# A change to a kernel

A Trainium2 kernel in raw Bass. Each change is traced through the code before it is run; then its result is given, and at the end why.

## The inputs

From the reference program:

~~~python
D_MODEL = 1024
BATCH = 1
SEQ = 256
DEPTH = 2
GRID_W = 64
CTX_LEN = 256
HEAD_DIM = 64
NA_HEADS = D_MODEL // (2 * HEAD_DIM)
GQA_HEADS = D_MODEL // (2 * HEAD_DIM)
GQA_KV_HEADS = GQA_HEADS // 4
GQA_GROUP = GQA_HEADS // GQA_KV_HEADS
NA_WIDTH = NA_HEADS * HEAD_DIM
GQA_WIDTH = GQA_HEADS * HEAD_DIM
GQA_KV_WIDTH = GQA_KV_HEADS * HEAD_DIM
MIX_WIDTH = NA_WIDTH + GQA_WIDTH
IN_WIDTH = 3 * NA_WIDTH + GQA_WIDTH + 2 * GQA_KV_WIDTH
IN_SPLITS = (NA_WIDTH, 2 * NA_WIDTH, 3 * NA_WIDTH, 3 * NA_WIDTH + GQA_WIDTH,
             3 * NA_WIDTH + GQA_WIDTH + GQA_KV_WIDTH)
NA_WIN_H = 8
NA_WIN_W = 16
RPB_H = 2 * NA_WIN_H - 1
RPB_W = 2 * NA_WIN_W - 1
D_FF = 2816
N_MOD = 9
Q_BLOCK = 128
ROPE_THETA = 10000.0
EPS = 1e-6
NEG_INF = -1e30
kernel_name = 'hybrid_na_gqa_macaron_dit'
_drawn_inputs = setup_inputs
def setup_inputs(seed: int = 0) -> dict:
    key = jax.random.key(seed)
    ks = jax.random.split(key, 24)
    f32 = jnp.float32
    def nrm(k, shape, s):
        return jax.random.normal(k, shape, f32) * s
    def gain(k, shape):
        return 1.0 + 0.05 * jax.random.normal(k, shape, f32)
    return {
        'x': nrm(ks[0], (BATCH, SEQ, D_MODEL), 1.0),
        'c': nrm(ks[1], (BATCH, D_MODEL), 1.0),
        'ctx': nrm(ks[2], (BATCH, CTX_LEN, D_MODEL), 1.0),
        'c_ctx': nrm(ks[3], (D_MODEL,), 1.0),
        'w_mod': nrm(ks[4], (DEPTH, D_MODEL, N_MOD * D_MODEL), 0.5 * D_MODEL ** -0.5),
        'b_mod': nrm(ks[5], (DEPTH, N_MOD * D_MODEL), 0.01),
        'norm_ffn1': gain(ks[6], (DEPTH, D_MODEL)),
        'ffn1_w13': nrm(ks[7], (DEPTH, D_MODEL, 2 * D_FF), D_MODEL ** -0.5),
        'ffn1_w2': nrm(ks[8], (DEPTH, D_FF, D_MODEL), D_FF ** -0.5),
        'norm_mix': gain(ks[9], (DEPTH, D_MODEL)),
        'w_in': nrm(ks[10], (DEPTH, D_MODEL, IN_WIDTH), D_MODEL ** -0.5),
        'na_rpb': nrm(ks[11], (DEPTH, NA_HEADS, RPB_H, RPB_W), 0.1),
        'gqa_q_norm': gain(ks[12], (DEPTH, HEAD_DIM)),
        'gqa_k_norm': gain(ks[13], (DEPTH, HEAD_DIM)),
        'out_norm_a': gain(ks[14], (DEPTH, NA_WIDTH)),
        'out_norm_b': gain(ks[15], (DEPTH, GQA_WIDTH)),
        'w_out': nrm(ks[16], (DEPTH, MIX_WIDTH, D_MODEL), MIX_WIDTH ** -0.5),
        'norm_ffn2': gain(ks[17], (DEPTH, D_MODEL)),
        'ffn2_w13': nrm(ks[18], (DEPTH, D_MODEL, 2 * D_FF), D_MODEL ** -0.5),
        'ffn2_w2': nrm(ks[19], (DEPTH, D_FF, D_MODEL), D_FF ** -0.5),
        'norm_f': gain(ks[20], (D_MODEL,)),
    }
def setup_inputs(seed=0):
    import zlib
    import numpy as np
    out = dict(_drawn_inputs(seed))
    spreads = {}
    factors = {'norm_ffn1': 5.451,
     'norm_mix': 3.332,
     'na_rpb': 8.0,
     'gqa_q_norm': 8.0,
     'gqa_k_norm': 8.0,
     'out_norm_a': 3.628,
     'out_norm_b': 3.476,
     'norm_ffn2': 5.781}
    for name, (base, spread) in spreads.items():
        noise = np.random.default_rng([zlib.crc32(name.encode()), seed]).standard_normal(out[name].shape)
        drawn = base * np.exp(spread * noise) if base else spread * noise
        out[name] = jnp.asarray(drawn.astype(out[name].dtype))
    for name, factor in factors.items():
        out[name] = (out[name] * factor).astype(out[name].dtype)
    return out
~~~

## The kernel

This version passes the check below. Parts that the changes do not touch are left out, as marked.

~~~python
from contextlib import ExitStack
import numpy as np
import concourse.bass as bass
from concourse import mybir
F32 = mybir.dt.float32
F32R = mybir.dt.float32r
ACT = mybir.ActivationFunctionType
ALU = mybir.AluOpType
P = 128
D = 1024
KT = D // P
DEPTH = 2
LAT = 256
TOK = 512
# ... lines 15 to 20 left out
FF = 2816
N_MOD = 9
# ... lines 23 to 25 left out
UW = 256
IN_W = 2304
QB_COL = 1536
CHUNKS = (4, 4, 3)
W2_UNITS = D // UW
FFN_UNITS = 2 * sum(CHUNKS) + W2_UNITS * len(CHUNKS)
IN_UNITS = IN_W // UW
OUT_UNITS = D // UW
LAYER_UNITS = 2 * FFN_UNITS + IN_UNITS + OUT_UNITS
UNITS = DEPTH * LAYER_UNITS
# ... lines 36 to 49 stand in the diff
    return layer * LAYER_UNITS + FFN_UNITS
def out_unit(layer):
    return in_unit(layer) + IN_UNITS
def x_before(layer, stage):
# ... lines 54 to 58 left out
def build(nc, xT, ctxT, vecs, bmod, consts, w_mod, w13_1, w2_1, w_in, rpb, w_out, w13_2, w2_2, outT):
    ctx = ExitStack()
    with ctx:
        def sem(name):
            return ctx.enter_context(nc.semaphore(name))
        at = [16512]
        def place(name, shape, dt, where=None):
            size = -(-4 * int(np.prod(shape[1:])) // 32) * 32
            if where is None:
                where = at[0]
                at[0] += size
            return nc.alloc_sbuf_tensor_at(name, shape, dt, offset=where)
        x = place("x", [P, KT, TOK], F32)
        h_hi_at = at[0]
        h_hi = place("h_hi", [P, KT, TOK], F32R)
        h_lo_at = at[0]
        h_lo = place("h_lo", [P, KT, TOK], F32R)
        o = place("o", [P, 4, D], F32, h_hi_at)
        y_out = place("y_out", [P, KT, LAT], F32, h_hi_at)
        bias = place("bias", [P, 2, HEADS, ROWS, GRID_W], F32, h_lo_at)
        hid_hi = place("hid_hi", [P, 8, TOK], F32R)
        hid_lo = place("hid_lo", [P, 8, TOK], F32R)
        raw = [place(f"raw{s}", [P, KT, UW], F32) for s in range(2)]
        mraw = [place(f"mraw{s}", [P, KT, UW], F32) for s in range(2)]
        whi = [place(f"whi{s}", [P, KT, UW], F32R) for s in range(2)]
        wlo = [place(f"wlo{s}", [P, KT, UW], F32R) for s in range(2)]
        k_hi = place("k_hi", [P, 5, TOK], F32R)
        k_lo = place("k_lo", [P, 5, TOK], F32R)
        v_hi = place("v_hi", [P, 4, 640], F32R)
        v_lo = place("v_lo", [P, 4, 640], F32R)
        scr_at = at[0]
        scr = [place(f"scr{i}", [P, TOK], F32) for i in range(6)]
        pt_hi = [place(f"pt_hi{i}", [P, 4, P], F32R, scr_at + (2 + i) * 4 * TOK) for i in range(2)]
        pt_lo = [place(f"pt_lo{i}", [P, 4, P], F32R, scr_at + (4 + i) * 4 * TOK) for i in range(2)]
        cst = place("cst", [P, C_COLS], F32)
        ones = place("ones", [P, P], F32)
        vec = place("vec", [P, DEPTH, V_COLS], F32)
        bm = place("bm", [P, DEPTH * 72], F32)
        mod = place("mod", [P, DEPTH * 72, 2], F32)
# ... lines 98 to 103 stand in the diff
        linv = place("linv", [P, 64], F32)
        oss = place("oss", [P, 8], F32)
        flag = place("flag", [P, 1], F32)
        assert at[0] <= nc.sbuf_usable_end, at[0]
# ... lines 108 to 112 left out
        bank = [ctx.enter_context(nc.psum_tensor(f"bank{b}", [P, TOK], F32)) for b in range(8)]
        const_in, x_in, bias_in, stored = sem("const_in"), sem("x_in"), sem("bias_in"), sem("stored")
        raw_in = [sem(f"raw_in{s}") for s in range(2)]
        w_hi = [sem(f"w_hi{s}") for s in range(2)]
        split = [sem(f"split{s}") for s in range(2)]
# ... lines 118 to 125 stand in the diff
        t_done, hf_done, hhi_done, h_done = (sem(n) for n in ("t_done", "hf_done", "hhi_done", "h_done"))
        qsq, qss_mm, qsd, qn_done, rot_mm, rope_done, q_hi_done, qk_done = (
            sem(n) for n in ("qsq", "qss_mm", "qsd", "qn_done", "rot_mm", "rope_done", "q_hi_done", "qk_done"))
        pj_hi, pj_done = sem("pj_hi"), sem("pj_done")
        bias_done, s_mm, nm_done, exp_done = (sem(n) for n in ("bias_done", "s_mm", "nm_done", "exp_done"))
        t_mm, pthi_done, ptlo_done, o_mm, o_done = (sem(n) for n in ("t_mm", "pthi_done", "ptlo_done", "o_mm", "o_done"))
        oss_done, orstd_done, onorm_done, yt_mm, y_hi_done, y_done = (
            sem(n) for n in ("oss_done", "orstd_done", "onorm_done", "yt_mm", "y_hi_done", "y_done"))
        f_done, g_masked = sem("f_done"), sem("g_masked")
        def tokens(layer, stage):
            return TOK if layer < DEPTH - 1 or stage < 2 else LAT
# ... lines 137 to 144 stand in the diff
            return 16 * (u // 2 + 1 + extra)
        def plain_tile(j, t, q_dst, k_dst, v_dst, b, Tq):
            if j < 5:
                return q_dst[:, 2 * (j - 3) + t, 0:Tq], bank[b + t][:, 0:Tq]
            if j < 7:
                return k_dst[:, 2 * (j - 5) + t, :], bank[b + t][:, :]
            c = (j - 7) * UW
            return v_dst[:, 2 * t:2 * t + 2, c:c + UW], bank[b + t][:, :].rearrange("p (a n) -> p a n", n=UW)
        block = ctx.enter_context(nc.Block())
        @block.sync
        def _(sp):
            sp.dma_start(x[:, :, 0:LAT], xT.rearrange("(k p) t -> p k t", p=P)).then_inc(x_in, 16)
            sp.dma_start(x[:, :, LAT:TOK], ctxT.rearrange("(k p) t -> p k t", p=P)).then_inc(x_in, 16)
            sp.dma_start(vec[:, :, :], vecs).then_inc(const_in, 16)
            sp.dma_start(bm[:, :], bmod).then_inc(const_in, 16)
            sp.dma_start(cst[:, :], consts).then_inc(const_in, 16)
            def load_unit(slot, gen, src):
# ... lines 162 to 196 stand in the diff
                win = w_in[layer].rearrange("(k p) n -> p k n", p=P)
                u = in_unit(layer)
                for j in range(2):
                    s = u % 2
                    if u >= 2:
                        sp.wait_ge(split[s], u // 2)
                    for t in range(2):
                        for g in range(2):
                            c = QB_COL + HD * (2 * j + t + 4 * g)
                            to = t * P + g * HD
                            sp.dma_start(raw[s][:, :, to:to + HD], win[:, :, c:c + HD]).then_inc(raw_in[s], 16)
                    u += 1
                for c in (2048, 0, 256, 512, 768, 1024, 1280):
                    load_unit(u % 2, u // 2, win[:, :, c:c + UW])
                    u += 1
# ... lines 212 to 217 stand in the diff
                for qr in range(ROWS):
                    for kr in range(ROWS):
                        src = bass.AP(tensor=rpb.tensor,
                                      offset=layer * HEADS * RPB_H * RPB_W + (kr - qr + 7) * RPB_W - (GRID_W - WIN_W),
# ... lines 222 to 232 stand in the diff
                ffn(layer, True)
            sp.wait_ge(f_done, KT)
            sp.dma_start(outT.rearrange("(k p) t -> p k t", p=P), y_out[:, :, :]).then_inc(stored, 16)
            sp.wait_ge(stored, 16)
        @block.scalar
        def _(act):
            def hi_split(u, i=0):
# ... lines 240 to 242 left out
                act.wait_ge(raw_in[s], arrivals(u) + i * 16)
                act.activation(whi[s][:, :, :], raw[s][:, :, :], ACT.Copy).then_inc(w_hi[s], 1)
            def squares(n, kts):
                T = norm_tok[n]
                for kt in kts:
# ... lines 248 to 251 left out
            def norm(n, shift):
                T = norm_tok[n]
                act.wait_ge(ssq_mm, n + 1)
                act.activation(scr[3][:, 0:T], bank[4][:, 0:T], ACT.Sqrt, bias=eps[:, 0:1],
                               scale=1.0 / D).then_inc(sd_done, 1)
                for kt in range(KT):
                    act.wait_ge(t_done, KT * n + kt + 1)
                    if n == len(norm_tok) - 1:
# ... lines 260 to 262 left out
                        continue
                    if kt >= 2:
                        act.wait_ge(h_done, KT * n + kt - 1)
                    for c in range(T // LAT):
                        sl = slice(c * LAT, (c + 1) * LAT)
                        act.activation(scr[4 + kt % 2][:, sl], scr[kt % 2][:, sl], ACT.Identity,
                                       scale=amul[:, kt, c:c + 1],
                                       bias=mod[:, 8 * shift + kt, c:c + 1]).then_inc(hf_done, 1)
            def ffn(layer, second):
                T = tokens(layer, 2 * second)
                u = ffn_unit(layer, second)
                tile = HTILES * (2 * layer + second)
                xb = x_before(layer, 2 * second)
                for chunk, n in enumerate(CHUNKS):
                    with act.Fori(0, n) as i:
                        hi_split(u + 2, i)
                        for t in range(2):
# ... lines 280 to 283 left out
                            act.activation(scr[t][:, 0:T], bank[2 + t][:, 0:T], ACT.Silu).then_inc(silu_done, 1)
                            act.wait_ge(prod_done, i * 2 + (TOKENS2 + tile + t + 1))
                            act.activation(hid_hi[:, bass.ds(i * 2 + t, 1), 0:T],
# ... lines 287 to 291 left out
                    for j in range(W2_UNITS):
                        update(u, j, xb, layer, 1 + 2 * second + layer * 3 if chunk == 2 else None)
                        u += 1
                    xb += KT
            def update(u, j, xb, layer, n):
                last = j == W2_UNITS - 1
                if not (last and n is not None) and u + 2 < UNITS:
                    hi_split(u + 2)
                if n is not None:
# ... lines 301 to 303 left out
                    if last and u + 2 < UNITS:
                        hi_split(u + 2)
            def mixer(layer):
                u = in_unit(layer)
# ... lines 308 to 311 left out
                def take(n):
                    T = chain_tok(n)
                    b = (0, 1, 2, 3, 0)[n]
                    if n >= 2:
                        act.wait_ge(qk_done, cb + n - 1)
                    uu = u + (0, 0, 1, 1, 2)[n]
                    if n % 2 == 0:
                        act.wait_ge(half_mm, uu + 1)
                    else:
                        act.wait_ge(unit_mm[uu % 2], uu // 2 + 1)
                    act.activation(scr[n % 2][:, 0:T], bank[b][:, 0:T], ACT.Copy).then_inc(achain, 1)
                    act.activation(scr[2 + n % 2][:, 0:T], bank[b][:, 0:T], ACT.Square).then_inc(qsq, 1)
                def deviation(n):
                    T = chain_tok(n)
                    act.wait_ge(qss_mm, cb + n + 1)
                    act.activation(scr[2 + n % 2][:, 0:T], bank[4 + n % 2][:, 0:T], ACT.Sqrt,
                                   bias=eps[:, 0:1], scale=1.0 / HD).then_inc(qsd, 1)
                def chain_hi(n):
                    T = chain_tok(n)
# ... lines 331 to 339 left out
                take(0)
                take(1)
# ... lines 342 to 347 left out
                take(2)
                take(3)
# ... lines 350 to 354 left out
                take(4)
                plain(2, 1, v_hi[:, :, 512:640], bank[1][:, :].rearrange("p (a n) -> p a n", n=P))
                plain(3, 0, hid_hi[:, 0, 0:Tq], bank[2][:, 0:Tq])
                deviation(4)
                plain(3, 1, hid_hi[:, 1, 0:Tq], bank[3][:, 0:Tq])
                hi_split(u + 5)
                chain_hi(4)
                for j in range(4, IN_UNITS):
# ... lines 363 to 368 left out
                for i in range(len(work) + 1):
                    if i < len(work):
# ... lines 371 to 375 left out
                        act.activation(scr[i % 2][:, 0:N], bank[i % 2][:, 0:N], ACT.Exp,
                                       bias=nmax[:, i:i + 1], scale=-1.0,
                                       accum_out=lsum[:, i:i + 1]).then_inc(exp_done, 1)
                    if i >= 1:
# ... lines 380 to 385 left out
                        act.activation(pt_hi[k % 2][:, 0:kk, :],
                                       bank[2 + k % 2][:, 0:kk * P].rearrange("p (a n) -> p a n", n=P),
# ... lines 388 to 390 left out
                oss0 = sum(2 * tokens(i, 2) // P for i in range(layer))
# ... lines 392 to 401 left out
                for ct in range(KT):
                    n = KT * layer + ct
                    act.wait_ge(yt_mm, n + 1)
                    act.activation(hid_hi[:, ct, 0:Tq], bank[ct % 4][:, 0:Tq], ACT.Copy,
                                   scale=vec[:, layer, V_GO + ct:V_GO + ct + 1]).then_inc(y_hi_done, 1)
                uo = out_unit(layer)
                xb = x_before(layer, 1)
                for j in range(OUT_UNITS):
                    update(uo + j, j, xb, layer, 3 * layer + 2)
            act.wait_ge(const_in, 48)
            act.activation(cs[:, :, :], vec[:, 0, V_C:V_C + 16].rearrange("p (k c) -> p k c", c=2),
# ... lines 413 to 427 left out
        def _(dve):
# ... lines 429 to 433 left out
            def lo_split(u, i=0):
                s = u % 2
                dve.wait_ge(w_hi[s], u // 2 + 1 + i)
                dve.tensor_tensor(wlo[s][:, :, :], raw[s][:, :, :], whi[s][:, :, :].bitcast(F32),
                                  ALU.subtract).then_inc(split[s], 1)
            def add_squares(n, kts):
                T = norm_tok[n]
                for kt in kts:
                    if kt == 0:
                        continue
                    dve.wait_ge(sq_done, KT * n + kt + 1)
                    if kt >= 2:
# ... lines 446 to 459 stand in the diff
                link(dve.scalar_tensor_tensor(
                    out=amul[:, :, :], in0=mod[:, c:c + 8, :], scalar=1.0,
                    in1=vec[:, layer, col:col + 8].unsqueeze(2).broadcast_to([P, 8, 2]),
                    op0=ALU.add, op1=ALU.mult))
            def prepare_gate(layer, chunk, factor):
                dve.wait_ge(mod_done, 4 * (9 * layer + chunk + 1))
                c = 8 * (9 * layer + chunk)
                link(dve.tensor_scalar(gate[:, :, :], mod[:, c:c + 8, :], factor, None, ALU.mult))
            def norm(n):
                T = norm_tok[n]
# ... lines 470 to 472 left out
                for kt in range(KT + 1):
                    if kt < KT:
# ... lines 475 to 479 left out
                        dve.tensor_tensor(scr[kt % 2][:, 0:T], x[:, kt, 0:T], scr[3][:, 0:T],
                                          ALU.mult).then_inc(t_done, 1)
# ... lines 482 to 485 left out
                                          ALU.subtract).then_inc(h_done, 1)
            def ffn(layer, second):
                T = tokens(layer, 2 * second)
# ... lines 489 to 502 stand in the diff
                                              ALU.mult).then_inc(prod_done, 1)
                            dve.wait_ge(hhid_done, i * 2 + (tile + t + 1))
                            one = "p (a t) -> p a t"
                            dve.tensor_tensor(hid_lo[:, bass.ds(i * 2 + t, 1), 0:T],
# ... lines 507 to 521 stand in the diff
                for t in range(2):
                    if t == 0:
                        dve.wait_ge(half_mm, u + 1)
                    else:
                        dve.wait_ge(unit_mm[u % 2], u // 2 + 1)
                    kt = 2 * j + t
                    for c in range(T // LAT):
                        sl = slice(c * LAT, (c + 1) * LAT)
                        ins = dve.scalar_tensor_tensor(out=x[:, kt, sl], in0=bank[banks[t]][:, sl],
                                                       scalar=gate[:, kt, c:c + 1], in1=x[:, kt, sl],
                                                       op0=ALU.mult, op1=ALU.add)
                    ins.then_inc(x_done, 1)
                last = j == W2_UNITS - 1
                if not (last and n is not None) and u + 2 < UNITS:
                    lo_split(u + 2)
                if n is not None:
                    add_squares(n, [2 * j, 2 * j + 1])
                    if last and u + 2 < UNITS:
                        lo_split(u + 2)
            def mixer(layer):
                u = in_unit(layer)
# ... lines 543 to 547 left out
                def head_norm(n):
                    T = chain_tok(n)
                    col = V_KN if n == 4 else V_QN
                    dve.wait_ge(qsd, cb + n + 1)
                    link(dve.reciprocal(scr[2 + n % 2][:, 0:T], scr[2 + n % 2][:, 0:T]))
                    dve.scalar_tensor_tensor(out=scr[n % 2][:, 0:T], in0=scr[n % 2][:, 0:T],
                                             scalar=vec[:, layer, col:col + 1], in1=scr[2 + n % 2][:, 0:T],
                                             op0=ALU.mult, op1=ALU.mult).then_inc(qn_done, 1)
                def rope(n):
                    q, tmp = scr[n % 2][:, 0:LAT], scr[2 + n % 2][:, 0:LAT]
                    dve.wait_ge(rot_mm, cb + n + 1)
                    dve.tensor_tensor(tmp, bank[6 + n % 2][:, 0:LAT], sinv, ALU.mult)
                    link(dve.tensor_tensor(q, q, cosv, ALU.mult))
                    dve.tensor_tensor(q, q, tmp, ALU.add).then_inc(rope_done, 1)
                def chain_lo(n):
                    T = chain_tok(n)
# ... lines 564 to 570 left out
                def plain_of(j, t):
                    b = 2 * (j % 2)
                    hi, src = plain_tile(j, t, hid_hi, k_hi, v_hi, b, Tq)
                    lo, _ = plain_tile(j, t, hid_lo, k_lo, v_lo, b, Tq)
# ... lines 575 to 590 left out
                plain(v_hi[:, :, 512:640], v_lo[:, :, 512:640], bank[1][:, :].rearrange("p (a n) -> p a n", n=P))
                plain(hid_hi[:, 0, 0:Tq], hid_lo[:, 0, 0:Tq], bank[2][:, 0:Tq])
                head_norm(4)
                plain(hid_hi[:, 1, 0:Tq], hid_lo[:, 1, 0:Tq], bank[3][:, 0:Tq])
                lo_split(u + 5)
                rope(4)
                chain_lo(4)
                for j in range(4, IN_UNITS):
                    plain_of(j, 0)
                    plain_of(j, 1)
# ... lines 601 to 607 stand in the diff
                        n = i0 + i
                        N = TOK if tt < 2 else TOK - LAT
                        dve.wait_ge(s_mm, n + 1)
                        S = bank[i % 2]
                        if not grouped and tt < 2:
                            dve.wait_ge(bias_done, layer + 1)
                            link(dve.scalar_tensor_tensor(
                                out=S[:, 0:LAT].rearrange("p (a b) -> p a b", a=ROWS), in0=bias[:, tt, hd, :, ::-1],
                                scalar=1.0 / SCALE, in1=S[:, 0:LAT].rearrange("p (a b) -> p a b", a=ROWS), op0=ALU.mult, op1=ALU.add))
                        dve.tensor_scalar(S[:, 0:N], S[:, 0:N], -SCALE, None, ALU.mult, ALU.min,
                                          accum_out=nmax[:, i:i + 1]).then_inc(nm_done, 1)
                    if 1 <= i <= len(work):
# ... lines 620 to 622 left out
                        dve.tensor_tensor(pt_lo[k % 2][:, 0:kk, :],
                                          bank[2 + k % 2][:, 0:kk * P].rearrange("p (a n) -> p a n", n=P),
                                          pt_hi[k % 2][:, 0:kk, :].bitcast(F32), ALU.subtract).then_inc(ptlo_done, 1)
                    if i >= 2:
                        k = i - 2
                        grouped, tt, hd = work[k]
                        link(dve.reciprocal(linv[:, k:k + 1], lsum[:, k:k + 1]))
                        dve.wait_ge(o_mm, i0 + k + 1)
# ... lines 631 to 639 stand in the diff
                    link(dve.reciprocal(oss[:, 4 * g:4 * g + tts], oss[:, 4 * g:4 * g + tts]))
                for g in (1, 0):
                    for tt in range(tts):
                        dve.tensor_scalar(o[:, tt, 512 * g:512 * (g + 1)], o[:, tt, 512 * g:512 * (g + 1)],
                                          oss[:, 4 * g + tt:4 * g + tt + 1], None, ALU.mult).then_inc(onorm_done, 1)
                for ct in range(KT):
                    dve.wait_ge(y_hi_done, KT * layer + ct + 1)
                    dve.scalar_tensor_tensor(out=hid_lo[:, ct, 0:Tq], in0=bank[ct % 4][:, 0:Tq],
                                             scalar=vec[:, layer, V_GO + ct:V_GO + ct + 1],
                                             in1=hid_hi[:, ct, 0:Tq].bitcast(F32),
                                             op0=ALU.mult, op1=ALU.subtract).then_inc(y_done, 1)
# ... lines 651 to 657 stand in the diff
            dve.memset(nmax[:, :], 0.0).then_inc(prod_done, TOKENS2)
# ... lines 659 to 669 stand in the diff
                norm(3 * layer + 1)
                mixer(layer)
                prepare(layer, V_N2, 6)
                norm(3 * layer + 2)
# ... lines 674 to 678 left out
        def _(pool):
            def norm(n):
                T = norm_tok[n]
# ... lines 682 to 684 left out
            def mask(layer):
                pool.wait_ge(bias_in, 16 * ROWS * ROWS * (layer + 1))
                masks = 0
                for lo, sign, base in ((WIN_W, -1, GRID_W - 1 + WIN_W // 2), (0, 1, WIN_W // 2 - GRID_W)):
                    for qt in range(2):
                        for p0 in (0, GRID_W):
                            v = bias[p0:p0 + GRID_W, qt].rearrange("p h r c -> p (h r) c")[:, :, lo:lo + GRID_W - WIN_W]
                            pool.affine_select(out=v, in_=v, compare_op=ALU.is_ge, fill=-1e30,
                                               base=base + sign * lo,
# ... lines 694 to 706 left out
        def _(pe):
            def product(out, terms, waits=None):
                n, of = terms
                for kt in range(n):
                    if waits is not None:
                        pe.wait_ge(waits[0], waits[1] + kt + 1)
                    a_hi, a_lo, b_hi, b_lo = of(kt)
                    pe.matmul(out, a_hi, b_hi, start=kt == 0, stop=False)
                    pe.matmul(out, a_hi, b_lo, start=False, stop=False)
                    mm = pe.matmul(out, a_lo, b_hi, start=False, stop=kt == n - 1)
                return mm
# ... lines 718 to 733 stand in the diff
                pe.matmul(bank[4][:, 0:T], ones[:, :], scr[2][:, 0:T], start=True, stop=True).then_inc(ssq_mm, 1)
            def ffn(layer, second):
                T = tokens(layer, 2 * second)
                n_norm = 3 * layer + 2 * second
# ... lines 738 to 749 stand in the diff
                            if j == 1 and xb > 0:
                                pe.wait_ge(x_done, xb)
                            for t in range(2):
                                pe.wait_ge((prod_done, silu_done)[j], i * 2 + (tile + t + 1))
# ... lines 754 to 761 stand in the diff
                        b = 4 if j % 2 == 0 else 2
                        for t in range(2):
                            if j >= 2:
                                pe.wait_ge(x_done, xb + 2 * (j - 2) + t + 1)
                            elif j == 0 and xb > 0:
                                pe.wait_ge(x_done, xb)
# ... lines 768 to 773 stand in the diff
            def mixer(layer):
                u0 = in_unit(layer)
                Tq = tokens(layer, 2)
                cb, pb = CHAINS * layer, PLAIN * layer
                xb = x_before(layer, 1)
                def tile_of(j, t):
# ... lines 780 to 786 left out
                    elif j == 2 and t == 0:
                        pe.wait_ge(qsq, cb + 1)
                    elif j == 2:
                        pe.wait_ge(qsq, cb + 2)
                    elif j == 3:
                        pe.wait_ge(qsq, cb + 3 + t)
                    elif j == 4 and t == 0:
                        pe.wait_ge(qsq, cb + 5)
                    elif j == 4:
                        pe.wait_ge(pj_done, pb + 1)
                    elif j >= 5:
                        pe.wait_ge(pj_done, pb + 2 * (j - 5) + t + 2)
                    wait = (h_done, KT * (3 * layer + 1)) if j == 0 and t == 0 else None
                    if j >= 7 or (j, t) == (2, 1):
                        c0, width, tts = (P, P, range(4)) if j == 2 else (0, UW, range(2 * t, 2 * t + 2))
                        for a, tt in enumerate(tts):
                            tk = slice(tt * P, (tt + 1) * P)
                            mm = product(bank[b][:, a * width:(a + 1) * width],
                                         (KT, lambda kt: (h_hi[:, kt, tk], h_lo[:, kt, tk],
                                                          whi[s][:, kt, c0:c0 + width], wlo[s][:, kt, c0:c0 + width])))
                    else:
                        T = Tq if j < 5 and j != 2 else TOK
                        mm = product(bank[b][:, 0:T], weights(s, t * P, P, h_hi, h_lo, T), wait)
                    mm.then_inc(half_mm if t == 0 else unit_mm[s], 1)
                def head_sums(n):
                    T = TOK if n == 4 else Tq
                    pe.wait_ge(qsq, cb + n + 1)
                    pe.matmul(bank[4 + n % 2][:, 0:T], blk, scr[2 + n % 2][:, 0:T], start=True,
                              stop=True).then_inc(qss_mm, 1)
                def rotate(n):
                    pe.wait_ge(qn_done, cb + n + 1)
                    pe.matmul(bank[6 + n % 2][:, 0:LAT], rot, scr[n % 2][:, 0:LAT], start=True,
# ... lines 819 to 837 left out
                for j in range(4, IN_UNITS):
                    tile_of(j, 0)
                    tile_of(j, 1)
                work = items(layer)
# ... lines 842 to 848 stand in the diff
                        half = HD * (hd // 4 if grouped else hd % 2)
                        qt = 4 + hd % 4 if grouped else hd // 2
                        kt = 4 if grouped else hd // 2
                        ks = slice(0, TOK) if tt < 2 else slice(LAT, TOK)
                        N = ks.stop - ks.start
                        pp = slice(half, half + HD)
                        tk = slice(tt * P, (tt + 1) * P)
                        if i >= 2:
                            pe.wait_ge(exp_done, i0 + i - 1)
                        product(bank[i % 2][:, 0:N],
                                (1, lambda _: (hid_hi[pp, qt, tk], hid_lo[pp, qt, tk], k_hi[pp, kt, ks], k_lo[pp, kt, ks]))
                                ).then_inc(s_mm, 1)
                    if 1 <= i <= len(work):
# ... lines 862 to 866 left out
                        for a in range(kk):
                            mm = pe.transpose(bank[2 + k % 2][:, a * P:(a + 1) * P], scr[k % 2][:, a * P:(a + 1) * P], ident)
                        mm.then_inc(t_mm, 1)
                    if i >= 2:
# ... lines 871 to 874 left out
                        pe.wait_ge(ptlo_done, i0 + k + 1)
                        if k >= 2:
                            pe.wait_ge(o_done, i0 + k - 1)
                        product(bank[4 + k % 2][:, 0:HD],
# ... lines 879 to 887 stand in the diff
                    ct = (c + 4) % KT
                    ct = c
                    if c >= 4:
                        pe.wait_ge(y_done, KT * layer + c - 3)
                    pe.wait_ge(onorm_done, n_on + 2 * tts)
                    for tt in range(tts):
                        mm = pe.transpose(bank[c % 4][:, tt * P:(tt + 1) * P], o[:, tt, ct * P:(ct + 1) * P], ident)
                    mm.then_inc(yt_mm, 1)
                for j in range(OUT_UNITS):
                    u = out_unit(layer) + j
                    s = u % 2
                    pe.wait_ge(split[s], u // 2 + 1)
                    b = 4 if j % 2 == 0 else 6
# ... lines 901 to 911 stand in the diff
            mod_unit(1)
# ... lines 913 to 918 stand in the diff
                mixer(layer)
                stats(3 * layer + 2)
                ffn(layer, True)
                stats(3 * layer + 3)
def _constants():
# ... lines 924 to 927 left out
    for m in range(P):
        first = m % 32 < 16
        c[m + 16 if first else m - 16, C_ROT + m] = -1.0 if first else 1.0
# ... lines 931 to 939 left out
def kernel(x, c, ctx, c_ctx, w_mod, b_mod, norm_ffn1, ffn1_w13, ffn1_w2, norm_mix, w_in, na_rpb,
           gqa_q_norm, gqa_k_norm, out_norm_a, out_norm_b, w_out, norm_ffn2, ffn2_w13, ffn2_w2, norm_f):
# ... lines 942 to 946 left out
    for i in range(DEPTH):
        cond = np.stack([columns(c), columns(c_ctx)], axis=2).reshape(P, 2 * KT)
        head = [np.concatenate([g[i], g[i]]).reshape(P, 1) for g in (np.asarray(gqa_q_norm), np.asarray(gqa_k_norm))]
        per_layer.append(np.concatenate(
            [columns(norm_ffn1[i]), columns(norm_mix[i]), columns(norm_ffn2[i]), columns(out_norm_a[i]),
             columns(out_norm_b[i]), *head, columns(norm_f), cond], axis=1))
    arrays = {
# ... lines 954 to 956 left out
        "w_out": w_out, "ffn2_w13": ffn2_w13, "ffn2_w2": ffn2_w2,
# ... lines 958 to 961 left out
    out = nc.dram_tensor("outT", (D, LAT), F32, kind="ExternalOutput").ap()
    build(nc, *args, out)
    r = run_bass_kernel_spmd(nc, [arrays], core_ids=[0])
    return np.ascontiguousarray(r.results[0]["outT"].T).reshape(1, LAT, D)
~~~

## The check

Each version is built for the chip and then run in the instruction-level simulator with its race detector on. The run must end, and the outputs must be finite and agree with the reference within bounds. A version can fail by a data race, a semaphore race, a deadlock, NaN or inf, wrong values, a read of memory that it has not written, or a refusal by the build. The simulator fills memory that was never written with NaN and refuses most reads of bytes that still belong to an earlier tile.

## Change 1, to the kernel above

~~~diff
--- before.py
+++ after.py
@@ -36,14 +36,37 @@
 HTILES = FF // P
 X_PER_FFN = KT * len(CHUNKS)
 MODS = DEPTH * N_MOD * D // UW
-MODS_FIRST = 2 * D // UW
-MODS_FFN = 2 * sum(CHUNKS)
-MOD_ATT0 = MODS_FIRST + MODS_FFN
+MODS_FIRST = 10
 CHAINS = 5
 PLAIN = 13
 V_N1, V_NMIX, V_N2, V_GO, V_QN, V_KN, V_NF, V_C, V_COLS = 0, 8, 16, 24, 32, 33, 34, 42, 58
 C_ID, C_BLK, C_ROT, C_COS, C_SIN, C_COLS = 0, 128, 256, 384, 640, 896
 TOKENS2 = 2
+MODS_BESIDE_W2 = (4, 4, 2)
+def mod_plan():
+    plan, used = {}, [[], []]
+    def take(place, slots):
+        plan[place] = []
+        for s in slots:
+            m = len(used[0]) + len(used[1])
+            if m < MODS:
+                plan[place].append((m, s, len(used[s]), used[s][-1] if used[s] else None))
+                used[s].append(m)
+    take("first", [m % 2 for m in range(MODS_FIRST)])
+    take("before pairs", [0])
+    for layer, second in ((0, False), (0, True), (1, False)):
+        if second:
+            take("w_out", [j % 2 for j in range(W2_UNITS)])
+        for chunk, n in enumerate(CHUNKS):
+            take(("pairs", layer, second, chunk), [1] * n)
+            take(("w2", layer, second, chunk), [j % 2 for j in range(MODS_BESIDE_W2[chunk])])
+    return plan
+PLAN = mod_plan()
+def planned(*place):
+    return PLAN.get(place[0] if len(place) == 1 else place, [])
+def paired(place):
+    assert len({(m - i, s, g - i) for i, (m, s, g, _) in enumerate(planned(*place))}) <= 1
+    return planned(*place)[0] if planned(*place) else None
 def ffn_unit(layer, second):
     return layer * LAYER_UNITS + (FFN_UNITS + IN_UNITS + OUT_UNITS if second else 0)
 def in_unit(layer):
@@ -98,6 +121,7 @@
         cs = place("cs", [P, KT, 2], F32)
         amul = place("amul", [P, KT, 2], F32)
         gate = place("gate", [P, KT, 2], F32)
+        macc = [place(f"macc{s}", [P, 2, UW], F32) for s in range(2)]
         eps = place("eps", [P, 1], F32)
         nmax = place("nmax", [P, 64], F32)
         lsum = place("lsum", [P, 64], F32)
@@ -118,8 +142,7 @@
         half_mm = sem("half_mm")
         unit_mm = [sem(f"unit_mm{s}") for s in range(2)]
         mod_in = [sem(f"mod_in{s}") for s in range(2)]
-        mod_mm = [sem(f"mod_mm{s}") for s in range(2)]
-        mod_done = sem("mod_done")
+        mod_step, mod_mm, mod_done = sem("mod_step"), sem("mod_mm"), sem("mod_done")
         ready, cs_done, dchain, achain = sem("ready"), sem("cs_done"), sem("dchain"), sem("achain")
         silu_done, prod_done, hhid_done, hid_done = (sem(n) for n in ("silu_done", "prod_done", "hhid_done", "hid_done"))
         x_done, sq_done, acc_done, ssq_mm, sd_done = (sem(n) for n in ("x_done", "sq_done", "acc_done", "ssq_mm", "sd_done"))
@@ -137,8 +160,9 @@
         norm_tok = [TOK] * 5 + [LAT] * 2
         def hf_before(n):
             return sum(KT * norm_tok[k] // LAT for k in range(n))
-        def mod_after(i):
-            return i >= 8
+        MSTEPS = 2 * KT
+        def mod_steps(m):
+            return MSTEPS * (m - MODS_FIRST)
         def arrivals(u):
             extra = sum(3 for layer in range(DEPTH) for j in range(2)
                         if in_unit(layer) + j <= u and (in_unit(layer) + j) % 2 == u % 2)
@@ -162,35 +186,42 @@
                 if not isinstance(gen, int) or gen > 0:
                     sp.wait_ge(split[slot], gen)
                 sp.dma_start(raw[slot][:, 0:src.shape[1], :], src).then_inc(raw_in[slot], 16)
-            def load_mod(slot, gen, col):
-                if not isinstance(gen, int) or gen > 0:
-                    sp.wait_ge(mod_mm[slot], gen)
-                sp.dma_start(mraw[slot][:, :, :], col).then_inc(mod_in[slot], 16)
             mod_v = [w_mod[i].rearrange("(k p) n -> p k n", p=P) for i in range(DEPTH)]
-            def mod_cols(m):
-                layer, c = divmod(m * UW, N_MOD * D)
-                return mod_v[layer][:, :, c:c + UW]
+            def load_mod(job, i=0):
+                m, s, _, prev = job
+                if not isinstance(i, int):
+                    sp.wait_ge(mod_step, i * MSTEPS + mod_steps(m))
+                elif prev is not None and prev < MODS_FIRST:
+                    sp.wait_ge(mod_mm, prev + 1)
+                elif prev is not None:
+                    sp.wait_ge(mod_step, mod_steps(prev + 1))
+                lay, c = divmod(m * UW, N_MOD * D)
+                cols = slice(c, c + UW) if isinstance(i, int) else bass.ds(i * UW + c, UW)
+                sp.dma_start(mraw[s][:, :, :], mod_v[lay][:, :, cols]).then_inc(mod_in[s], 16)
             def ffn(layer, second):
                 w13 = (w13_2 if second else w13_1)[layer].rearrange("(k p) n -> p k n", p=P)
                 w2 = (w2_2 if second else w2_1)[layer].rearrange("(k p) n -> p k n", p=P)
                 u = ffn_unit(layer, second)
                 pair = 0
-                for n in CHUNKS:
+                for chunk, n in enumerate(CHUNKS):
+                    job = paired(("pairs", layer, second, chunk))
                     def pair_loads(i):
                         for j, base in enumerate((0, FF)):
                             c = base + pair * UW
                             load_unit((u + j) % 2, i + (u + j) // 2, w13[:, :, bass.ds(i * UW + c, UW)])
-                        if layer == 0 and not second:
-                            for j in range(2):
-                                m = MODS_FIRST + 2 * pair + j
-                                load_mod(m % 2, i + m // 2, mod_v[0][:, :, bass.ds(i * (2 * UW) + m * UW, UW)])
+                        if job:
+                            load_mod(job, i)
                     if u == 0:
-                        pair_loads(0)
+                        for j, base in enumerate((0, FF)):
+                            sp.dma_start(raw[j][:, :, :], w13[:, :, base:base + UW]).then_inc(raw_in[j], 16)
+                        load_mod(job, 0)
                     with sp.Fori(1 if u == 0 else 0, n) as i:
                         pair_loads(i)
                     u += 2 * n
                     for j in range(W2_UNITS):
                         load_unit(u % 2, u // 2, w2[:, 2 * pair:2 * pair + 2 * n, j * UW:(j + 1) * UW])
+                        for mod_job in planned("w2", layer, second, chunk)[j:j + 1]:
+                            load_mod(mod_job)
                         u += 1
                     pair += n
             def mixer(layer):
@@ -212,6 +243,8 @@
                 wo = w_out[layer].rearrange("(k p) n -> p k n", p=P)
                 for j in range(OUT_UNITS):
                     load_unit(u % 2, u // 2, wo[:, :, j * UW:(j + 1) * UW])
+                    if layer == 0:
+                        load_mod(planned("w_out")[j])
                     u += 1
                 last = in_unit(layer) + IN_UNITS - 1
                 sp.wait_ge(unit_mm[last % 2], last // 2 + 1)
@@ -222,11 +255,8 @@
                                       ap=[[1, GRID_W], [RPB_H * RPB_W, HEADS], [1, GRID_W]])
                         p0 = GRID_W * (qr % 2)
                         sp.dma_start(bias[p0:p0 + GRID_W, qr // 2, :, kr, :], src).then_inc(bias_in, 16)
-                if layer == 0:
-                    for m in range(MOD_ATT0, MODS):
-                        load_mod(m % 2, m // 2, mod_cols(m))
-            for m in range(MODS_FIRST):
-                load_mod(m % 2, m // 2, mod_cols(m))
+            for job in planned("first") + planned("before pairs"):
+                load_mod(job)
             for layer in range(DEPTH):
                 ffn(layer, False)
                 mixer(layer)
@@ -446,14 +476,26 @@
                         dve.wait_ge(acc_done, (KT - 1) * n + kt - 1)
                     dve.tensor_tensor(scr[2][:, 0:T], scr[2][:, 0:T], scr[kt % 2][:, 0:T],
                                       ALU.add).then_inc(acc_done, 1)
-            def mod_out(m, i=0):
-                s = m % 2
-                dve.wait_ge(mod_mm[s], m // 2 + 1 + i)
-                a = i * 4 + 2 * m
-                dve.tensor_tensor(mod[:, bass.ds(a, 2), :] if not isinstance(i, int) else mod[:, 2 * m:2 * m + 2, :],
-                                  bank[6 + s][:, 0:4].rearrange("p (a c) -> p a c", c=2),
-                                  (bm[:, bass.ds(a, 2)] if not isinstance(i, int) else bm[:, 2 * m:2 * m + 2])
-                                  .unsqueeze(2).broadcast_to([P, 2, 2]), ALU.add).then_inc(mod_done, 1)
+            def mod_sum(job, kts, i=0):
+                m, s, g, _ = job
+                for kt in kts:
+                    if kt == 0:
+                        dve.wait_ge(mod_in[s], i * 16 + 16 * (g + 1))
+                        dve.wait_ge(mod_mm, i + m)
+                    for c in range(2):
+                        if kt == 0:
+                            dve.tensor_scalar(macc[s][:, c, :], mraw[s][:, kt, :], cs[:, kt, c:c + 1], None,
+                                              ALU.mult).then_inc(mod_step, 1)
+                            continue
+                        dve.wait_ge(mod_step, i * MSTEPS + (mod_steps(m) + 2 * kt + c - 1))
+                        dve.scalar_tensor_tensor(out=macc[s][:, c, :], in0=mraw[s][:, kt, :], scalar=cs[:, kt, c:c + 1],
+                                                 in1=macc[s][:, c, :], op0=ALU.mult, op1=ALU.add).then_inc(mod_step, 1)
+            def mod_out(m, b, i=0):
+                dve.wait_ge(mod_mm, m + 1 + i)
+                a = i * 2 + 2 * m
+                cols = slice(a, a + 2) if isinstance(i, int) else bass.ds(a, 2)
+                dve.tensor_tensor(mod[:, cols, :], bank[b][:, 0:4].rearrange("p (a c) -> p a c", c=2),
+                                  bm[:, cols].unsqueeze(2).broadcast_to([P, 2, 2]), ALU.add).then_inc(mod_done, 1)
             def prepare(layer, col, chunk):
                 dve.wait_ge(mod_done, min(MODS, 4 * (9 * layer + chunk + 2)))
                 c = 8 * (9 * layer + chunk + 1)
@@ -489,14 +531,15 @@
                 u = ffn_unit(layer, second)
                 tile = HTILES * (2 * layer + second)
                 xb = x_before(layer, 2 * second)
-                mods = layer == 0 and not second
-                m = MODS_FIRST
                 for chunk, n in enumerate(CHUNKS):
+                    job = paired(("pairs", layer, second, chunk))
+                    jobs = planned("w2", layer, second, chunk)
                     with dve.Fori(0, n) as i:
-                        if mods:
-                            mod_out(m, i)
-                            mod_out(m + 1, i)
+                        if job:
+                            mod_sum(job, range(KT // 2), i)
                         lo_split(u + 2, i)
+                        if job:
+                            mod_sum(job, range(KT // 2, KT), i)
                         for t in range(2):
                             dve.wait_ge(silu_done, i * 2 + (TOKENS2 + tile + t + 1))
                             dve.tensor_tensor(scr[2 + t][:, 0:T], scr[t][:, 0:T], bank[t][:, 0:T],
@@ -507,15 +550,20 @@
                                               scr[2 + t][:, 0:T].rearrange(one, a=1),
                                               hid_hi[:, bass.ds(i * 2 + t, 1), 0:T].bitcast(F32),
                                               ALU.subtract).then_inc(hid_done, 1)
+                        if job:
+                            mod_out(job[0], 6 + job[1], i)
                         lo_split(u + 3, i)
                     u += 2 * n
                     tile += 2 * n
-                    m += 2 * n
                     if chunk == 0:
                         prepare_gate(layer, 2 + 6 * second, 0.5)
                     for j in range(W2_UNITS):
+                        for mod_job in jobs[j:j + 1]:
+                            mod_sum(mod_job, range(KT))
                         update(u, j, (4, 5) if j % 2 == 0 else (2, 3), T,
                                1 + 2 * second + layer * 3 if chunk == 2 else None)
+                        for mod_job in jobs[j:j + 1]:
+                            mod_out(mod_job[0], 6 + mod_job[1])
                         u += 1
                     xb += KT
             def update(u, j, banks, T, n):
@@ -601,7 +649,6 @@
                     lo_split(u + j + 2)
                 work = items(layer)
                 i0 = ITEMS0[layer]
-                m = MOD_ATT0
                 for i in range(len(work) + 2):
                     if i < len(work):
                         grouped, tt, hd = work[i]
@@ -631,9 +678,6 @@
                         c = 512 * grouped + HD * hd
                         dve.tensor_scalar(o[:, tt, c:c + HD], bank[4 + k % 2][:, 0:HD], linv[:, k:k + 1], None,
                                           ALU.mult).then_inc(o_done, 1)
-                    if layer == 0 and mod_after(i) and m < MODS:
-                        mod_out(m)
-                        m += 1
                 tts = Tq // P
                 dve.wait_ge(orstd_done, 2 * layer + 2)
                 for g in range(2):
@@ -651,7 +695,11 @@
                 prepare_gate(layer, 5, 1.0)
                 uo = out_unit(layer)
                 for j in range(OUT_UNITS):
+                    if layer == 0:
+                        mod_sum(planned("w_out")[j], range(KT))
                     update(uo + j, j, (4, 5) if j % 2 == 0 else (6, 7), Tq, 3 * layer + 2)
+                    if layer == 0:
+                        mod_out(planned("w_out")[j][0], j % 2)
             dve.memset(ones[:, :], 1.0)
             dve.memset(eps[:, 0:1], EPS).then_inc(ready, 1)
             dve.memset(lsum[:, :], 1.0).then_inc(silu_done, TOKENS2)
@@ -659,11 +707,14 @@
             dve.wait_ge(prod_done, TOKENS2)
             add_squares(0, range(KT))
             for m in range(MODS_FIRST):
-                mod_out(m)
+                mod_out(m, 6 + m % 2)
             prepare(0, V_N1, 0)
             lo_split(0)
             norm(0)
             lo_split(1)
+            for job in planned("before pairs"):
+                mod_sum(job, range(KT))
+                mod_out(job[0], 6)
             for layer in range(DEPTH):
                 ffn(layer, False)
                 prepare(layer, V_NMIX, 3)
@@ -718,16 +769,24 @@
             def weights(s, c0, width, rhs_hi, rhs_lo, T, n=KT):
                 return n, lambda kt: (whi[s][:, kt, c0:c0 + width], wlo[s][:, kt, c0:c0 + width],
                                       rhs_hi[:, kt, 0:T], rhs_lo[:, kt, 0:T])
-            def mod_unit(m, i=0):
+            def mod_total(m, s, b, i=0):
+                pe.wait_ge(mod_done, m - 1 + i)
+                pe.wait_ge(mod_step, i * MSTEPS + mod_steps(m + 1))
+                for t in range(2):
+                    for c in range(2):
+                        mm = pe.matmul(bank[b][:, 2 * t + c:2 * t + c + 1], macc[s][:, c, t * P:(t + 1) * P],
+                                       ones[:, 0:1], start=True, stop=True)
+                mm.then_inc(mod_mm, 1)
+            def mod_unit(m):
                 s = m % 2
                 if m >= 2:
-                    pe.wait_ge(mod_done, m - 1 + i * 2)
-                pe.wait_ge(mod_in[s], 16 * (m // 2 + 1) + i * 16)
+                    pe.wait_ge(mod_done, m - 1)
+                pe.wait_ge(mod_in[s], 16 * (m // 2 + 1))
                 for t in range(2):
                     for kt in range(KT):
                         mm = pe.matmul(bank[6 + s][:, 2 * t:2 * t + 2], mraw[s][:, kt, t * P:(t + 1) * P],
                                        cs[:, kt, :], start=kt == 0, stop=kt == KT - 1)
-                mm.then_inc(mod_mm[s], 1)
+                mm.then_inc(mod_mm, 1)
             def stats(n):
                 T = norm_tok[n]
                 pe.wait_ge(acc_done, (KT - 1) * (n + 1))
@@ -738,12 +797,9 @@
                 u = ffn_unit(layer, second)
                 tile = HTILES * (2 * layer + second)
                 xb = x_before(layer, 2 * second)
-                m = MODS_FIRST
                 for chunk, n in enumerate(CHUNKS):
+                    job = paired(("pairs", layer, second, chunk))
                     with pe.Fori(0, n) as i:
-                        if layer == 0 and not second:
-                            mod_unit(m, i)
-                            mod_unit(m + 1, i)
                         for j in range(2):
                             s = (u + j) % 2
                             pe.wait_ge(split[s], i + ((u + j) // 2 + 1))
@@ -754,8 +810,9 @@
                                 mm = product(bank[2 * j + t][:, 0:T], weights(s, t * P, P, h_hi, h_lo, T),
                                              (h_done, KT * n_norm) if j == 0 and t == 0 else None)
                                 mm.then_inc(half_mm if t == 0 else unit_mm[s], 1)
+                                if j == 1 and t == 0 and job:
+                                    mod_total(job[0], job[1], 6 + job[1], i)
                     u += 2 * n
-                    m += 2 * n
                     for j in range(W2_UNITS):
                         s = u % 2
                         pe.wait_ge(split[s], u // 2 + 1)
@@ -768,6 +825,8 @@
                             mm = product(bank[b + t][:, 0:T], weights(s, t * P, P, hid_hi, hid_lo, T, 2 * n),
                                          (hid_done, tile) if j == 0 and t == 0 else None)
                             mm.then_inc(half_mm if t == 0 else unit_mm[s], 1)
+                        for mod_job in planned("w2", layer, second, chunk)[j:j + 1]:
+                            mod_total(mod_job[0], mod_job[1], 6 + mod_job[1])
                         u += 1
                     tile += 2 * n
                     xb += KT
@@ -842,7 +901,6 @@
                 i0 = ITEMS0[layer]
                 pe.wait_ge(qk_done, cb + CHAINS)
                 pe.wait_ge(pj_done, pb + PLAIN)
-                m = MOD_ATT0
                 for i in range(len(work) + 2):
                     if i < len(work):
                         grouped, tt, hd = work[i]
@@ -879,9 +937,6 @@
                                 (kk, lambda a: (pt_hi[k % 2][:, a, :], pt_lo[k % 2][:, a, :],
                                                 v_hi[:, 4 - kk + a, c:c + HD], v_lo[:, 4 - kk + a, c:c + HD]))
                                 ).then_inc(o_mm, 1)
-                    if layer == 0 and mod_after(i) and m < MODS:
-                        mod_unit(m)
-                        m += 1
                 tts = Tq // P
                 n_on = sum(2 * tokens(i, 2) // P for i in range(layer))
                 for c in range(KT):
@@ -901,11 +956,11 @@
                     for t in range(2):
                         if j >= 2:
                             pe.wait_ge(x_done, xb + 2 * (j - 2) + t + 1)
-                        elif j == 1 and t == 0 and layer == 0:
-                            pe.wait_ge(mod_done, MODS)
                         mm = product(bank[b + t][:, 0:Tq], weights(s, t * P, P, hid_hi, hid_lo, Tq),
                                      (y_done, KT * layer) if j == 0 and t == 0 else None)
                         mm.then_inc(half_mm if t == 0 else unit_mm[s], 1)
+                    if layer == 0:
+                        mod_total(planned("w_out")[j][0], j % 2, j % 2)
             pe.wait_ge(ready, 1)
             pe.wait_ge(cs_done, 1)
             mod_unit(0)
@@ -913,6 +968,8 @@
             stats(0)
             for m in range(2, MODS_FIRST):
                 mod_unit(m)
+            for m, s, _, _ in planned("before pairs"):
+                mod_total(m, s, 6)
             for layer in range(DEPTH):
                 ffn(layer, False)
                 stats(3 * layer + 1)
~~~

### Trace

1. Hunks in order.
- Header: `MODS_FIRST = 10`, `MOD_ATT0` gone, `mod_plan` and its lookups added.
- SBUF: `macc` added, two [P,2,256] F32.
- Semaphores: the `mod_mm` pair becomes one, `mod_step` is new, `mod_after` gives way to `mod_steps`.
- Sync queue: `load_mod` takes a job; pair loops, w2 units and w_out units issue `mraw` loads; the loads after the bias transfers go.
- Vector: `mod_sum` and `mod_out(m, b, i)`, placed in the pair loop, w2, w_out and before the pairs; the attention loop loses `mod_out`.
- Tensor: `mod_total` into banks 6, 7, 0 and 1; `mod_unit` only for the first ten; the attention loop loses `mod_unit`, and w_out loses its `MODS` wait.

2. The plan by hand. MODS = 2*9*1024/256 = 72. "first" is 0..9 alternating. "before pairs" is m=10, slot 0, g=5, prev 8. Chunk 0 pairs are 11..14 in slot 1, g=5..8; its w2 jobs are 15..18 in slots 0,1,0,1 (prev 10, 14, 15, 16). Chunk 1 is 19..22 and 23..26; chunk 2 is 27..29 and 30, 31. "w_out" is 32 (s0, prev 30), 33 (s1, prev 31), 34 (s0, prev 32), 35 (s1, prev 33). Layer 0's second FFN takes 36..56, layer 1's first takes 57..71. Layer 1 starts at unit 36, so no pair run straddles two weight layers. The `paired` assertion holds, and empty places give None.

3. Space, in bytes. 16512 + five 16384 tiles = 98432; raw, mraw, whi, wlo add 65536 (163968); k and v 40960 (204928); scr 12288 (217216); cst 3584, ones 512, vec 480, bm 576, mod 1152 (223520); cs, amul, gate 192; macc 4096 (227808); eps 32, nmax, lsum, linv 768, oss and flag 64 give 228672. The Trainium skill gives 224 KiB active, 229376, with a 16 KiB scratch that the 16512 start already steps over. That is 704 bytes under; the exact value of `sbuf_usable_end` is not printed.

4. Arithmetic and operands. `macc[p,c,col]` sums w*cs over kt, and a matmul with `ones[:, 0:1]` sums the partitions into column 2t+c, which is the layout `mod_out` reads. All operands are F32 SBUF with PSUM output. Each of the four matmuls has start=True, which per the Trainium skill clears written bits over the bank but not data; none accumulates. `cs` reaches the vector engine through `mod_mm`, whose increments follow the tensor engine's `cs_done` wait. `ones` is covered by `ready`.

5. Is each `macc` update ordered? Step (kt, c) waits for mod_steps(m)+2kt+c-1. The previous write of that half is step index 2kt-2+c, so its count is exactly that. The kt=0 write waits `mod_mm` >= m, so all earlier totals have read `macc`. Ordered.

6. Can bank 7 be overwritten while `mod_out` of the previous pair job reads it? `mod_total` waits only `mod_done` >= m-1+i, one short. It also waits `mod_step` >= 16*(m+i+1-10), and those increments come from `mod_sum`, after that `mod_out` in the vector queue, which the Trainium skill calls strict FIFO. The printed `ins.then_inc(x_done, 1)` likewise lets one increment stand for earlier reads. Bank 0 in w_out: all eight `y_done` come first; before the next FFN's product, `h_done` follows the last `mod_out`. Closed.

7. Pair loop on the first FFN. Trip 0: load 11 waits `mod_mm` >= 10. Trip 1: load 12 waits `mod_step` >= 32, the sums of 10 and 11. Trip 3: load 14 waits 64. The sum of 13 lies in vector trip 2, after `lo_split` of unit 6, which the sync queue loads before mod 14. `mod_total` stands after the half-0 product of j=1 and waits for a sum needing unit 2i+2's high split; that whi slot is free once unit 2i's products end. No cycle.

8. w2 units, chunk 0. The sync queue runs unit 8, load 15, unit 9, load 16 (waits 80: sum 14), unit 10, load 17 (waits 96: sum 15), unit 11, load 18 (sum 16). The vector engine does sum 15 before update 0, whose `lo_split` wants unit 10; load 16 ahead of it needs only sum 14. Update 1 wants unit 11, behind load 17, which needs only sum 15. Chunk 1's first pair load (m=19) waits 144, sums through 18, and units 12 and 13 precede it. This interleaving runs.

9. Consumers of `mod`. `prepare_gate(0, 2)` wants 12 and 15 are out after chunk 0. `prepare(0, V_NMIX, 3)` wants 20 of 31. The gate of w_out wants 24. `prepare(0, V_N2, 6)` wants 32 of 36. Layer 1's first preparation wants 44 of 57. All met.

10. w_out loads in layer 0's mixer. The sync queue runs
`load_unit(u % 2, u // 2, wo[:, :, j * UW:(j + 1) * UW])` then `load_mod(planned("w_out")[j])` for j=0..3, and only afterwards `sp.wait_ge(unit_mm[last % 2], last // 2 + 1)` and the bias transfers `.then_inc(bias_in, 16)`. j=0: job 32, prev 30, waits mod_steps(31) = 336, met by the FFN. j=1: job 33, prev 31, waits 352, met. j=2: the weight load itself passes, because `lo_split(u + j + 2)` splits the first two w_out units inside the projection. Then job 34, prev 32, is not below 10, so the wait is `mod_step` >= mod_steps(33) = 368, the completed sum of mod 32.

11. Who raises `mod_step` from 352 to 368? Only `mod_sum(planned("w_out")[0], range(KT))`, placed in the vector queue after `prepare_gate(layer, 5, 1.0)`, behind the whole attention loop and the output norm. Can attention finish without the bias? For every item with `not grouped and tt < 2` the vector queue does `dve.wait_ge(bias_done, layer + 1)`. The mask on the Pool queue starts with `pool.wait_ge(bias_in, 16 * ROWS * ROWS * (layer + 1))`. The line incrementing `bias_done` is left out, but the printed mask works on the loaded tile.

12. Is `bias_in` raised elsewhere? The only printed increment is the transfer in the sync queue after the w_out loop. The queue stands at job 34 before any of them. The cycle: sync waits for sum 32; sum 32 waits in the vector queue behind attention; attention waits for the masked bias; the mask waits for transfers queued behind sync's wait. Previously the post-bias mod loads stood below the transfers, and the four w_out weight loads needed only splits made during the projection, so this edge is new.

13. Remaining places: `mod_in[s]` never has two loads in flight, since each load of a slot waits for the sum or product of the previous one. `mod_step`, `mod_mm` and `mod_done` each have one incrementing engine. No race precedes the stop.

14. Weighing: space is tight but adds up, and orderings through layer 0's first FFN hold. The w_out prefetch of job 34 needs two slots to be drained before attention, and the cycle of step 12 holds on every schedule. The forecast is a hang in layer 0's mixer.

Verdict before the run: it deadlocks (chance of passing: 3 in 100).

### Result

The version deadlocked.

~~~text
DeadlockException: Deadlock detected!
simulate(): machine quiescent with 9 timeline(s) still parked — deadlock:
  Core 0: DVE waits for PL, PL waits for SP, SP waits for DVE.
  The program has branches, so an instruction said to be still to come may never run.
  Core 0: DVE is stuck at I-4033 (TensorScalarPtr, kernel.py:661): bias_done (Sem145) is 0 and must be >= 1. PL I-7032 (Memset, kernel.py:749) would add 1, but comes 17 instructions after I-7008, where PL is stuck; 1 more instruction would add to it.
  Core 0: PL is stuck at I-7008 (RegisterMove, just before kernel.py:743): bias_in (Sem102) is 0 and must be >= 256. SP I-303 (DMACopy, kernel.py:257) would add 16, but comes 3 instructions after I-297, where SP is stuck; 31 more instructions would add to it.
  Core 0: SP is stuck at I-297 (DMACopy, kernel.py:200): mod_step (Sem115) is 352 and must be >= 368. DVE I-4379 (TensorScalarPtr, kernel.py:487) would add 1, but comes 218 instructions after I-4033, where DVE is stuck; 415 more instructions would add to it.
  Core 0: PE is stuck at I-9658 (EventSemaphore, just before kernel.py:926): exp_done (Sem148) is 32 and must be >= 33. ACT I-1313 (Activation, kernel.py:406) would add 1, but comes 1 instruction after I-1312, where ACT is stuck; 63 more instructions would add to it.
  Core 0: ACT is stuck at I-1312 (EventSemaphore, just before kernel
~~~

## Trying a fix

Step 12 of the trace names this cycle. DVE lacks bias_done, PL has bias_in 0 of 256, and SP holds at mod_step 352 of 368, the load of mod 34. The bias transfers must come before the w_out mod loads, as the removed MOD_ATT0 loads did.

~~~diff
--- before.py
+++ after.py
@@ -244,6 +244,4 @@
                 for j in range(OUT_UNITS):
                     load_unit(u % 2, u // 2, wo[:, :, j * UW:(j + 1) * UW])
-                    if layer == 0:
-                        load_mod(planned("w_out")[j])
                     u += 1
                 last = in_unit(layer) + IN_UNITS - 1
@@ -256,4 +254,7 @@
                         p0 = GRID_W * (qr % 2)
                         sp.dma_start(bias[p0:p0 + GRID_W, qr // 2, :, kr, :], src).then_inc(bias_in, 16)
+                if layer == 0:
+                    for job in planned("w_out"):
+                        load_mod(job)
             for job in planned("first") + planned("before pairs"):
                 load_mod(job)
~~~

Bias transfers no longer wait for attention. Load 34 then needs sum 32, and load 35 sum 33, which precede updates 0 and 1; the next FFN's first weight unit is wanted only by update 2, so no new cycle forms. Job order, slots and counts are unchanged. The risk is a fault in w_out's banks 0 and 1 or in the later FFNs, which have not run yet; their waits recount correctly, so passing is likely. Chance of passing: 88 in 100.

The patched version passed the check.

The run confirms that the cycle is gone, and nothing it hid shows; the patched version was not run on a chip. The patch cures the fault, with more order than needed. "The bias transfers must come before the w_out mod loads" holds for jobs 34 and 35 only: jobs 32 and 33 wait for 336 and 352, met before attention. Their prefetch ahead of the bias transfers is given up. The clause "as the removed MOD_ATT0 loads did" misplaces those loads: they stood after the bias transfers, which is where the patch puts the w_out mod loads.

## Why change 1 failed

The rule, from the code, is that a queue cannot pass its own unmet wait. A slot-reuse wait on the sync queue therefore must not depend on work that needs a transfer issued later on that queue. Before the change, the mod loads in the mixer stood after the bias transfers, and the w_out weight loads waited only for splits made in the projection. The same semaphore waits would hang a chip (not run).

The trace in hindsight. Steps 10 to 12 decided it, with 352, 368 and the cycle exactly as reported.

Step 9, "wants 20 of 31": mods 0 to 31 are out by then, so 32; the conclusion stands. Step 14, "needs two slots to be drained": the wait of 368 needs only the sum of mod 32 in slot 0, not that of 33. Step 7, sum of 13 "after `lo_split` of unit 6": kt 0 to 3 stand before that split, only kt 4 to 7 after it; no cycle follows.

Step 3 left `sbuf_usable_end` open; the simulation ran, so the space sufficed. Step 11 lacked the line raising `bias_done`; the message places it on Pool. The failing run reached layer 0's attention, so steps 7 and 8 found no stall there. The w_out bank reuse in step 6 ran first in the patched version, which passed.

To carry over. When prefetch loads with slot-reuse waits are added to an in-order DMA queue, find for each wait the engine position that satisfies it, and check that this position does not depend on a transfer issued later on the same queue.
